# A change to a kernel

A Trainium2 kernel in Tile. Each change is traced through the code before it is run; then its result is given, and at the end why.

## The inputs

From the reference program:

~~~python
D_MODEL = 2048
BATCH = 1
SEQ = 256
DEPTH = 1
HGRN_WIDTH = D_MODEL // 2
HGRN_HEAD_DIM = 128
HGRN_HEADS = HGRN_WIDTH // HGRN_HEAD_DIM
CHUNK = 64
ATTN_WIDTH = D_MODEL - HGRN_WIDTH
ATTN_HEAD_DIM = 128
ATTN_HEADS = ATTN_WIDTH // ATTN_HEAD_DIM
ATTN_KV_HEADS = 2
KV_WIDTH = ATTN_KV_HEADS * ATTN_HEAD_DIM
WINDOW = 128
ATTN_BLOCK = 128
KEY_SPAN = ATTN_BLOCK + 2 * WINDOW
REL_BUCKETS = 32
REL_MAX_DIST = 128
D_FF = 5632
EPS = 1e-6
NEG_INF = -1e30
IN_SPLITS = (HGRN_WIDTH, HGRN_WIDTH, HGRN_WIDTH, HGRN_WIDTH, HGRN_WIDTH, ATTN_WIDTH, KV_WIDTH, KV_WIDTH)
IN_COLS = sum(IN_SPLITS)
kernel_name = "hymba_hgrn2_swa_macaron_sandwich"
_drawn_inputs = setup_inputs
def setup_inputs(seed: int = 0) -> dict:
    key = jax.random.key(seed)
    ks = jax.random.split(key, 20)
    f32 = jnp.float32
    def w(k, shape, fan_in):
        return jax.random.normal(k, shape, f32) * fan_in ** -0.5
    def gain(k, shape):
        return 1.0 + 0.02 * jax.random.normal(k, shape, f32)
    return {
        "x": jax.random.normal(ks[0], (BATCH, SEQ, D_MODEL), f32),
        "pre_norm_ffn1": gain(ks[1], (DEPTH, D_MODEL)),
        "post_norm_ffn1": gain(ks[2], (DEPTH, D_MODEL)),
        "w_ffn1_gate_up": w(ks[3], (DEPTH, D_MODEL, 2 * D_FF), D_MODEL),
        "w_ffn1_down": w(ks[4], (DEPTH, D_FF, D_MODEL), D_FF),
        "pre_norm_mix": gain(ks[5], (DEPTH, D_MODEL)),
        "post_norm_mix": gain(ks[6], (DEPTH, D_MODEL)),
        "w_mix_in": w(ks[7], (DEPTH, D_MODEL, IN_COLS), D_MODEL),
        "hgrn_lower_bounds_fwd": 0.1 * jax.random.normal(ks[8], (DEPTH + 1, HGRN_WIDTH), f32),
        "hgrn_lower_bounds_bwd": 0.1 * jax.random.normal(ks[9], (DEPTH + 1, HGRN_WIDTH), f32),
        "hgrn_out_norm": gain(ks[10], (DEPTH, HGRN_WIDTH)),
        "attn_sink": 0.5 * jax.random.normal(ks[11], (DEPTH, ATTN_HEADS), f32),
        "w_mix_out": w(ks[12], (DEPTH, HGRN_WIDTH + ATTN_WIDTH, D_MODEL), HGRN_WIDTH + ATTN_WIDTH),
        "pre_norm_ffn2": gain(ks[13], (DEPTH, D_MODEL)),
        "post_norm_ffn2": gain(ks[14], (DEPTH, D_MODEL)),
        "w_ffn2_gate_up": w(ks[15], (DEPTH, D_MODEL, 2 * D_FF), D_MODEL),
        "w_ffn2_down": w(ks[16], (DEPTH, D_FF, D_MODEL), D_FF),
        "rel_bias_table": 0.5 * jax.random.normal(ks[17], (REL_BUCKETS, ATTN_HEADS), f32),
    }
def setup_inputs(seed=0):
    import zlib
    import numpy as np
    out = dict(_drawn_inputs(seed))
    spreads = {}
    factors = {'post_norm_ffn1': 3.557,
     'post_norm_mix': 3.98,
     'hgrn_out_norm': 11.974,
     'attn_sink': 86.2,
     'pre_norm_ffn2': 17.918,
     'post_norm_ffn2': 96.523,
     'rel_bias_table': 2.712}
    for name, (base, spread) in spreads.items():
        noise = np.random.default_rng([zlib.crc32(name.encode()), seed]).standard_normal(out[name].shape)
        drawn = base * np.exp(spread * noise) if base else spread * noise
        out[name] = __import__('jax').numpy.asarray(drawn.astype(out[name].dtype))
    for name, factor in factors.items():
        out[name] = (out[name] * factor).astype(out[name].dtype)
    return out
~~~

## The kernel

This version passes the check below. Parts that the changes do not touch are left out, as marked.

~~~python
import math
from contextlib import ExitStack
import numpy as np
import concourse.bass as bass
import concourse.tile as tile
from concourse import mybir
from concourse.masks import make_identity
from concourse._compat import with_exitstack
F32 = mybir.dt.float32
F32R = mybir.dt.float32r
U8 = mybir.dt.uint8
I32 = mybir.dt.int32
BF16 = mybir.dt.bfloat16
AF = mybir.ActivationFunctionType
ALU = mybir.AluOpType
AX = mybir.AxisListType
P = 128
D = 2048
T = 256
DFF = 5632
KT = D // P
EPS = 1e-6
NEG = -1e30
CHUNK = 64
HEADS = 8
HD = 128
WINDOW = 128
REL_BUCKETS = 32
REL_MAX_DIST = 128
REL_W = 512
# ... lines 31 to 56 left out
):
    nc = tc.nc
    const = ctx.enter_context(tc.tile_pool(name="const", bufs=1))
    xp = ctx.enter_context(tc.tile_pool(name="xp", bufs=1))
    rawp = ctx.enter_context(tc.tile_pool(name="rawp", bufs=3))
    ringp = ctx.enter_context(tc.tile_pool(name="ringp", bufs=1))
    psum = ctx.enter_context(tc.tile_pool(name="psum", bufs=4, space=bass.MemoryType.PSUM))
    dram = ctx.enter_context(tc.tile_pool(name="dram", bufs=1, space=bass.MemoryType.DRAM))
    uid = [0]
    def nm(s):
        uid[0] += 1
        return f"{s}_{uid[0]}"
    def pa():
        return psum.tile([P, 512], F32, tag="pa", name=nm("pa"))
    def pb():
        return psum.tile([P, 512], F32, tag="pb", name=nm("pb"))
    def new_X():
        return xp.tile([P, 2, D], F32, tag="X", name=nm("X"))
    res = {"X": new_X()}
    def load_x(m, q, n=1):
        sl = slice(q * 512, (q + n) * 512)
        nc.sync.dma_start(res["X"][:, m, sl], x[0, m * P : (m + 1) * P, sl])
    warm = const.tile([P, 4], F32, tag="warm", name="warm")
    nc.vector.memset(warm, 0.0)
    nc.scalar.activation(warm, warm, AF.Silu)
    ident = const.tile([P, P], F32, tag="ident", name="ident")
    make_identity(nc, ident)
    ones = const.tile([P, P], F32, tag="ones", name="ones")
    nc.vector.memset(ones, 1.0)
    mhalf = const.tile([P, 4], F32, tag="mhalf", name="mhalf")
    nc.vector.memset(mhalf, -0.5)
    stat = ctx.enter_context(tc.tile_pool(name="stat", bufs=4))
    stat.tile([P, 104], F32, tag="line", name="line", bufs=1)
    def to_columns(srcs, tag, eng):
        rows = const.tile([P, P], F32, tag="rows", name=nm("rows"))
        r0 = 0
        for src in srcs:
            n = src.shape[0] // P
            eng.dma_start(rows[r0 : r0 + n, :], src.rearrange("(j p) -> j p", p=P))
            r0 += n
        cols = const.tile([P, r0], F32, tag=tag, name=tag)
        ps = pb()
        nc.tensor.transpose(ps[:, :r0], rows[:r0, :], ident[:r0, :r0])
        nc.vector.tensor_copy(cols, ps[:, :r0])
        return cols
    idle = stat.tile([P, 512], BF16, tag="jk", name="idle", bufs=1)
    nc.vector.memset(idle, 0.0)
    def busy(n):
        bank = pb()
        for i in range(n):
            nc.tensor.matmul(bank, idle[:, 0:P], idle, start=(i == 0), stop=(i == n - 1))
# ... lines 108 to 111 left out
    R = const.tile([P, T], F32, tag="R", name="R")
    scales = const.tile([P, 8], F32, tag="scales", name="scales")
    rs2, two, rest = (scales[:, 2 * i : 2 * i + 2] for i in range(3))
    RING = 5
    ring_h, ring_l = (
        ringp.tile([P, RING * 1024], F32R, tag=t, name=f"ring{t}") for t in "hl"
    )
    ring = [0]
    def places(n):
        out = []
        while n:
            at = ring[0] % RING
            some = min(n, RING - at)
            ring[0] += some
            n -= some
            cs = slice(at * 1024, (at + some) * 1024)
            out.append((ring_h[:, cs], ring_l[:, cs]))
        return out
    def load(src, between=None):
        raw = rawp.tile([P, 2048], F32, tag="raw", name=nm("raw"))
        if len(src.shape) == 4:
            dst = raw.rearrange("p (a n b) -> p a n b", a=src.shape[1], n=src.shape[2])
            parts = [(dst[:, a], src[:, a]) for a in range(src.shape[1])]
        else:
            parts = [(raw.rearrange("p (a b) -> p a b", a=src.shape[1]), src)]
        for i, (to, of) in enumerate(parts):
            if i and between:
                between()
            nc.sync.dma_start(to, of)
        return raw
    def split_load(src, pool=None, between=None):
        return split(load(src, between), pool)
    def split(raw, pool=None):
        if pool:
            hs, ls = zip(*(split_half(raw, i, pool) for i in range(2)))
            return hs, ls
        hs, ls = [], []
        n = 0
        for h, l in places(2):
            some = h.shape[1]
            part = raw[:, n : n + some]
            n += some
            for o in range(0, some, 1024):
                nc.scalar.copy(h[:, o : o + 1024], part[:, o : o + 1024])
                hs.append(h[:, o : o + 1024])
                ls.append(l[:, o : o + 1024])
            nc.vector.tensor_tensor(l, part, h.bitcast(F32), ALU.subtract)
        return hs, ls
    def split_half(raw, i, pool=None):
        part = raw[:, i * 1024 : (i + 1) * 1024]
        if pool:
            h, l = (pool.tile([P, 1024], F32R, tag=t, name=nm(t)) for t in "hl")
        else:
            [(h, l)] = places(1)
        split_act(h, l, part)
        return h, l
    def split_act(hi, lo, src):
        nc.scalar.copy(hi, src)
        nc.vector.tensor_tensor(lo, src, hi.bitcast(F32), ALU.subtract)
    def rsqrt_of(ssq, scale, eps):
        tot = stat.tile([P, 1], F32, tag="tot", name=nm("tot"))
        nc.vector.tensor_reduce(tot, ssq, axis=AX.X, op=ALU.add)
        v = stat.tile([P, 1], F32, tag="v", name=nm("v"))
        nc.vector.tensor_scalar(v, tot, scale, eps, ALU.mult, ALU.add)
        r = stat.tile([P, 1], F32, tag="r", name=nm("r"))
        nc.gpsimd.tensor_tensor(r, v, mhalf[:, 0:1], ALU.pow)
        return r
    far = {}
    shim = ctx.enter_context(tc.tile_pool(name="shim", bufs=1, side="right"))
    shim.tile([P, 104], F32, tag="shim", name="shim")
    def open_far(bufs):
        far["cm"] = tc.tile_pool(name=nm("far"), bufs=bufs, side="right", reuse_waits="tile")
        far["pool"] = far["cm"].__enter__()
    def close_far():
        far["cm"].__exit__(None, None, None)
    def new_xt():
        open_far(2)
        return [far["pool"].tile([P, 8, 2, T], F32R, tag="xt", name=nm("xt")) for _ in range(2)]
    def turn(m, q):
        bank = pa() if m == 0 else pb()
        for j in range(4):
            k = q * 4 + j
            nc.tensor.transpose(
                bank[:, j * P : (j + 1) * P], res["X"][:, m, k * P : (k + 1) * P], ident
            )
        return bank
    last = {}
    def take_views(m, q, gain, xt, bank, js=range(4)):
        for j in js:
            k = q * 4 + j
            src = bank[:, j * P : (j + 1) * P]
            hi, lo = (xt[k // 8][:, k % 8, i, m * P : (m + 1) * P] for i in range(2))
            yield src, gain[:, k : k + 1], hi, lo
    def take_hi(*a):
        for src, g, hi, lo in take_views(*a):
            last["act"] = nc.scalar.mul(hi, src, g)
    def take_lo(*a):
        for src, g, hi, lo in take_views(*a):
            nc.vector.scalar_tensor_tensor(
                lo, src, g, hi.bitcast(F32), ALU.mult, ALU.subtract
            )
    def take(*a):
        take_hi(*a)
        take_lo(*a)
    def pre_stats():
        with tc.issue_after(last["act"].ins):
            pre_stats_now()
    def pre_stats_now():
        for m in range(2):
            ssq = stat.tile([P, 4], F32, tag="ssq", name=nm("ssq"))
            for q in range(4):
                jk = stat.tile([P, 512], BF16, tag="jk", name=nm("jk"), bufs=1)
                nc.scalar.activation(
                    jk, res["X"][:, m, q * 512 : (q + 1) * 512], AF.Square, accum_out=ssq[:, q : q + 1]
                )
            r = rsqrt_of(ssq, 1.0 / D, EPS)
            last["rs2"] = nc.vector.tensor_copy(rs2[:, m : m + 1], r)
    def power_and_rest():
        for part, a, b in ((two, 0x7F800000, 0), (rest, 0x007FFFFF, 0x3F800000)):
            nc.vector.tensor_scalar(
                part.bitcast(I32), rs2.bitcast(I32), a, b, ALU.bitwise_and, ALU.bitwise_or
            )
    def spread(factor=rs2):
        ps = pb()
        for m in range(2):
            dg = stat.tile([P, P], F32, tag="dg", name=nm("dg"), bufs=2)
            nc.vector.tensor_scalar(dg, ident, factor[:, m : m + 1], None, ALU.mult)
            nc.tensor.matmul(ps[:, m * P : (m + 1) * P], ones, dg, start=True, stop=True)
        nc.vector.tensor_copy(R, ps[:, :T])
    def xcol(xt, k, part=None):
        t = xt[k // 8][:, k % 8]
        if part is None:
            return t.rearrange("p a t -> p (a t)")
        return t[:, part, :]
    def chunk_T(w, c0, kh, **kw):
        return split_load(
            w[kh * 1024 : (kh + 1) * 1024, c0 : c0 + 256].rearrange("(k p) c -> p k c", p=P),
            **kw,
        )
    def proj_T(*a, **kw):
        for _ in proj_T_pieces(*a, **kw):
            pass
    def proj_T_pieces(w, c0, xt, slot, khs=(0, 1), parts=None):
        for i, kh in enumerate(khs):
            hs, ls = parts[i] if parts else chunk_T(w, c0, kh)
            def weights(t, kk, f):
                o = (kk % 4) * 256 + f * P
                return t[kk // 4][:, o : o + P]
            def big(kk, f):
                k = kh * 8 + kk
                nc.tensor.matmul(
                    slot[f], weights(hs, kk, f), xcol(xt, k), start=(k == 0), stop=(k == KT - 1)
                )
            def small(kk, f):
                nc.tensor.matmul(
                    slot[f][:, 0:T],
                    weights(ls, kk, f),
                    xcol(xt, kh * 8 + kk, 0),
                    start=False,
                    stop=False,
                )
# ... lines 273 to 282 left out
        def __init__(self, w, c0, slot):
            self.w, self.c0, self.slot = w, c0, slot
        def load(self):
            raws = [load(source_N(self.w, self.c0, 512, kc)) for kc in range(2)]
            self.parts = [split(raws[0]), ([], [])]
            self.late = raws[1]
        def more(self, i):
            for part, of in zip(self.parts[1], split_half(self.late, i)):
                part.append(of)
        def pieces(self, m, xt):
            for k in range(8):
                hs, ls = self.parts[k // 4]
                products_N(xt, self.slot, m, k, hs[k % 4 // 2], ls[k % 4 // 2], k % 2 * 512, 512)
                if k % 2:
                    yield
    def source_N(w, c0, n, kc):
        kn = 2048 // n
        return w[kc * kn * P : (kc + 1) * kn * P, c0 : c0 + n].rearrange("(k p) c -> p k c", p=P)
    def products_N(xt, slot, m, k, h, l, o, n):
        xh = xcol(xt, k, 0)[:, m * P : (m + 1) * P]
        xl = xcol(xt, k, 1)[:, m * P : (m + 1) * P]
        dst = slot[m][:, 0:n]
        nc.tensor.matmul(dst, xh, h[:, o : o + n], start=(k == 0), stop=False)
        nc.tensor.matmul(dst, xh, l[:, o : o + n], start=False, stop=False)
        nc.tensor.matmul(dst, xl, h[:, o : o + n], start=False, stop=(k == KT - 1))
    def proj_N(w, c0, n, xt, slot, k0=0):
        kn = 2048 // n
        half = kn // 2
        for kc in range(k0 // kn, KT // kn):
            hs, ls = split_load(source_N(w, c0, n, kc))
            for m in range(2):
                for kk in range(kn):
                    i = kk // half
                    products_N(xt, slot, m, kc * kn + kk, hs[i], ls[i], kk % half * n, n)
    S3, S1, S2, S4 = range(4)
    def sums_of(u, w):
        nc.vector.tensor_tensor(
            w[:, 0:2, :], u[:, 0, :].rearrange("p (m t) -> p m t", m=2), u[:, :, P:T], ALU.subtract
        )
        nc.vector.tensor_tensor(w[:, S2, :], w[:, S1, :], u[:, 0, 0:P], ALU.subtract)
        nc.vector.tensor_tensor(w[:, S4, :], u[:, 1, 0:P], w[:, S2, :], ALU.add)
        return w
    class Blocks:
        AHEAD = False
        ahead = None
        def __init__(self, tiles, sums):
            self.tiles, self.sums = tiles, sums
        def begin(self, order, c=None):
            self.order, self.pos, self.seen = order, 0, {}
            self.c = c or [[pa(), pa()], [pb(), pb()]]
            self.p = None
            at = [i for i, u in enumerate(order) if u in self.sums]
            some = len(at)
            plain = len(order) - some
            self.after = at[-1] + 1 if at else len(order) - 1
            self.rest = 6 * (len(order) - self.after - 1)
            self.of = {}
            for i in range(4):
                self.of["p", i] = 3 * some
                self.of["c", i // 2, i % 2] = 6 * plain + (3 * some if i < 3 else 0)
        def bank(self, at):
            return self.p[at[1]] if at[0] == "p" else self.c[at[1]][at[2]]
        def three(self, at, ah, al, h, l):
            for lhs, rhs in ((ah, h), (ah, l), (al, h)):
                n = self.seen.get(at, 0) + 1
                self.seen[at] = n
                ends = self.of[at] - (self.rest if at[0] == "c" else 0)
                nc.tensor.matmul(
                    self.bank(at),
                    lhs,
                    rhs,
                    start=(n == 1),
                    stop=n in (ends, self.of[at]),
                    skip_group_check=n > ends,
                )
        def plain(self, u, hs, ls, m, n, k):
            a = self.tiles[u]
            ms = slice(m * P, (m + 1) * P)
            cs = slice(n * 512, (n + 1) * 512)
            self.three(("c", m, n), a[:, k, 0, ms], a[:, k, 1, ms], hs[k][:, cs], ls[k][:, cs])
        def seven(self, u, aside=None):
            self.left_early(u)
            raw = load(self.source(u))
            if aside:
                aside()
            b11, b12, b21, b22 = (raw[:, i * 512 : (i + 1) * 512] for i in range(4))
            four = raw.rearrange("p (i c) -> p i c", i=4)
            h, l = self.one_block()
            split_act(h, l, b11)
            nc.vector.tensor_tensor(
                four[:, 0:2], four[:, 0::3], four[:, 1:2].to_broadcast([P, 2, 512]), ALU.add
            )
            lower = split_half(raw, 1)
            nc.vector.tensor_tensor(b22, b11, b22, ALU.add)
            nc.vector.tensor_tensor(b21, b22, b21, ALU.add)
            if aside:
                aside()
            upper, last = zip(*split(raw))
            if not self.p:
                self.p = [pa(), pa(), pb(), pb()]
            a, w = self.tiles[u], self.left_sums(u)
            def lhs(k, m):
                return [a[:, k, i, m * P : (m + 1) * P] for i in range(2)]
            def summed(j):
                return [w[:, j, i, :] for i in range(2)]
            def rhs(two, n):
                return [x[:, n * 512 : (n + 1) * 512] for x in two]
            for at, left, right in (
                (("p", 0), lhs(0, 0), (h, l)),
                (("c", 0, 0), lhs(1, 0), rhs(lower, 0)),
                (("c", 0, 1), summed(S4), rhs(lower, 1)),
                (("p", 1), summed(S1), rhs(upper, 0)),
                (("p", 3), summed(S3), rhs(upper, 1)),
                (("p", 2), summed(S2), rhs(last, 1)),
                (("c", 1, 0), lhs(1, 1), rhs(last, 0)),
            ):
                self.three(at, *left, *right)
        def left_early(self, u):
            pass
# ... lines 402 to 415 left out
        def begin_next(self):
            if len(self.ahead) == 1:
                self.ahead.append(load(self.source(self.ahead[0])))
            else:
                self.ahead += split_half(self.ahead[1], 0)
        def work(self, upto):
            while self.pos < upto:
                u = self.order[self.pos]
# ... lines 424 to 445 left out
    class Pairs(Blocks):
        HELD = 2
        AHEAD = True
        def __init__(self, w, orders, tiles, sums, room, gain_src, stored=False):
            super().__init__(tiles, sums)
            self.stored, self.left = stored, {}
            self.w, self.orders = w, orders
            self.room, self.post, self.gain_src = room, None, gain_src
            self.ssq = [
                stat.tile([P, 4], F32, tag="ssqr", name=nm("ssqr"), bufs=2) for _ in range(2)
            ]
            self.y = {}
            open_far(2)
            self.run(0)
        def run(self, now):
            self.now = now
            self.begin(self.orders[now])
        def source(self, u):
            src = self.w[u * 2 * P : (u + 1) * 2 * P, self.now * 1024 : (self.now + 1) * 1024]
            return src.rearrange("(k p) c -> p k c", p=P)
        def left_sums(self, u):
            if u in self.left:
                return self.left.pop(u)
            w = far["pool"].tile(
                [P, 4, 2, P], F32R, tag="sp", name=nm("sp"), bufs=4 if self.stored else 2
            )
            if self.stored:
                nc.sync.dma_start(w.bitcast(F32), self.sums[u])
            else:
                split_act(w[:, :, 0, :], w[:, :, 1, :], self.sums[u])
            return w
        def left_early(self, u):
            if self.stored:
                self.left[u] = self.left_sums(u)
        def one_block(self):
            return (
                far["pool"].tile([P, 512], F32R, tag=t, name=nm(t)) for t in ("ha", "la")
            )
        def half_gain(self, pool):
            pg = pool.tile([P, 1024], F32, tag="pg", name=nm("pg"), bufs=1)
            cs = slice(self.now * 1024, (self.now + 1) * 1024)
            nc.sync.dma_start(pg, self.gain_src[0:1, cs].broadcast_to([P, 1024]))
            self.pg = pg
        def folded(self):
            if self.now == 0:
                wide = self.room.tile([P, 2, 512], F32, tag="sp", name=nm("y"), bufs=2)
                y = [
                    [
                        self.room.tile([P, 512], F32, tag="z", name=nm("y")),
                        self.room.tile([P, 512], F32, tag="s", name=nm("y")),
                    ],
                    [wide[:, i, :] for i in range(2)],
                ]
            else:
                t = self.post.tile([P, 2, 2, 512], F32, tag="tmp", name=nm("y"), bufs=1)
                y = [[t[:, m, n, :] for n in range(2)] for m in range(2)]
            for m in range(2):
                for n in range(2):
                    self.y[m, 2 * self.now + n] = y[m][n]
            return y
        def squares(self, m, n):
            jk = stat.tile([P, 512], BF16, tag="jk", name=nm("jk"), bufs=1)
            q = 2 * self.now + n
            nc.scalar.activation(
                jk, self.c[m][n], AF.Square, accum_out=self.ssq[m][:, q : q + 1]
            )
        def gains(self, m, n, dst=None):
            if dst is None:
                dst = self.y[m, 2 * self.now + n]
            nc.vector.tensor_tensor(
                dst, self.c[m][n], self.pg[:, n * 512 : (n + 1) * 512], ALU.mult
            )
        def first_run(self):
            self.work(len(self.orders[0]))
            for m in range(2):
                for n in range(2):
                    self.squares(m, n)
                    self.gains(m, n)
            self.run(1)
        def finish(self, mul, post, new_x=None, gain=None, lead=None):
            order = self.orders[1]
            n_order = len(order)
            self.post = post
            self.work(n_order - self.HELD)
            held = []
            for u in order[n_order - self.HELD :]:
                held.append((u, *split_load(self.source(u), post)))
            close_far()
            self.half_gain(post)
            if new_x:
                new_x()
            X = res["X"]
            if lead:
                lead.load()
            r = [None, None]
            y = self.y
            def products(m, n, part):
                for u, k, hs, ls in [
                    (u, k, hs, ls) for u, hs, ls in held for k in range(2)
                ][part]:
                    self.plain(u, hs, ls, m, n, k)
            def squares(m, n):
                self.squares(m, n)
                if n == 1:
                    r[m] = rsqrt_of(self.ssq[m], 1.0 / (D * mul * mul), EPS / (mul * mul))
            gains = self.gains
            def update(m, q):
                sl = slice(q * 512, (q + 1) * 512)
                nc.vector.scalar_tensor_tensor(
                    X[:, m, sl], y[m, q], r[m], X[:, m, sl], ALU.mult, ALU.add
                )
            def update_aside(m, q):
                sl = slice(q * 512, (q + 1) * 512)
                nc.scalar.mul(y[m, q], y[m, q], r[m])
                nc.gpsimd.tensor_tensor(X[:, m, sl], X[:, m, sl], y[m, q], ALU.add)
# ... lines 561 to 563 left out
                def store(m, q):
                    sl = slice(q * 512, (q + 1) * 512)
                    nc.sync.dma_start(out[0, m * P : (m + 1) * P, sl], X[:, m, sl])
                def in_place(n):
                    gains(1, n, dst=self.c[1][n])
                    y[1, 2 + n] = self.c[1][n]
# ... lines 570 to 593 left out
            banks = {}
            def turned(m, q):
                banks[m, q] = turn(m, q)
            def hi(m, q):
                take_hi(m, q, gain, xt, banks[m, q])
            def lo(m, q):
                take_lo(m, q, gain, xt, banks[m, q])
# ... lines 601 to 614 left out
                def took(m, q):
                    hi(m, q)
                    lo(m, q)
# ... lines 618 to 645 left out
    def post_pool():
        return tc.tile_pool(name=nm("post"), bufs=4, reuse_waits="tile")
    def halves_sum(z, banks):
        for f in range(2):
            nc.scalar.copy(z[:, f, :], banks[f][:, T : 2 * T])
            nc.vector.tensor_tensor(z[:, f, :], banks[f][:, 0:T], z[:, f, :], ALU.add)
    def bcR():
        return R[:, None, :].to_broadcast([P, 2, T])
    NG = DFF // 512
    NU = DFF // 256
    LATE = 8
    MIXED_IN = (1, 3, 5)
    MIXED = (*range(0, 18, 2), 20, 21)
    def pair_of(xt, u):
        return xt[u // 4][:, u % 4 * 2 : u % 4 * 2 + 2]
    class Gated(Blocks):
        def __init__(self, w, c):
            super().__init__({}, {})
            self.w = w.rearrange("(k p) (n c) -> p k n c", p=P, n=2)
            self.group(0, c)
        def group(self, g, c=None):
            self.g = g
            self.begin(range(KT // 2), c)
        def source(self, u):
            return self.w[:, 2 * u : 2 * u + 2, :, self.g * 512 : (self.g + 1) * 512]
        def left_sums(self, u):
            return self.sums[u]
        def one_block(self):
            self.blocks.reverse()
            return self.blocks[0]
        def see(self, xt):
            for u in range(KT // 2):
                self.tiles[u] = pair_of(xt, u)
        def load(self):
            raws = [load(self.source(u)) for u in range(2)]
            self.parts = [split(raws[0]), ([], [])]
            self.late = raws[1]
        def more(self, i):
            for part, of in zip(self.parts[1], split_half(self.late, i)):
                part.append(of)
        def piece(self, u, k, m):
            for n in range(2):
                self.plain(u, *self.parts[u], m, n, k)
        def pieces(self, m, xt):
            self.see(xt)
            for u in range(2):
                for k in range(2):
                    self.piece(u, k, m)
                    yield
            self.pos = 2
    def ffn(gated, w_dn, post_gain, again, gain=None, lead=None, aside=None):
        with ExitStack() as st:
            work = st.enter_context(tc.tile_pool(name=nm("wk"), bufs=1, reuse_waits="tile"))
            late = st.enter_context(tc.tile_pool(name=nm("hl"), bufs=LATE, reuse_waits="tile"))
            early_cm = tc.tile_pool(name=nm("he"), bufs=NU - LATE, reuse_waits="tile")
            early = early_cm.__enter__()
            hts, sums = [], {}
            rooms = []
            def room_for(tag):
                return work.tile([P, 512], F32, tag=tag, name=nm(tag))
            def where_X_was(i):
                if not rooms:
                    t = xp.tile([P, 4, 1024], F32R, tag="X", name=nm("rooms"))
                    rooms.extend(t[:, i] for i in range(4))
                return rooms[i]
            def even(u):
                x = gated.tiles[u].rearrange("p k i t -> p (k i) t")
                nc.vector.tensor_tensor(
                    x, x.bitcast(F32), R[:, None, :].to_broadcast([P, 4, T]), ALU.mult
                )
                if u in MIXED_IN:
                    x = gated.tiles[u].bitcast(F32)
                    whole = room_for("z").rearrange("p (k t) -> p k t", k=2)
                    nc.vector.tensor_tensor(whole, x[:, :, 0, :], x[:, :, 1, :], ALU.add)
                    ws = sums_of(whole, room_for("s").rearrange("p (j t) -> p j t", j=4))
                    if MIXED_IN.index(u) == 2:
                        w = where_X_was(1).rearrange("p (j i t) -> p j i t", j=4, i=2)
                    else:
                        w = work.tile([P, 4, 2, P], F32R, tag="sp", name=nm("xs"), bufs=2)
                    split_act(w[:, :, 0, :], w[:, :, 1, :], ws)
                    gated.sums[u] = w
            def folded():
                a, b = room_for("z"), room_for("s")
                return [[a, b], [a, b]]
            gated.folded = folded
            def units(c, scale):
                zs = []
                for m in range(2):
                    z = room_for("zs"[m])
                    nc.scalar.activation(z, c[m][0], AF.Silu, scale=scale[:, m : m + 1])
                    nc.vector.scalar_tensor_tensor(
                        z, c[m][1], scale[:, m : m + 1], z, ALU.mult, ALU.mult
                    )
                    zs.append(z)
                yield
                for j in range(2):
                    bank = (pa, pb)[j]()
                    for i in range(2):
                        for m in range(2):
                            o = i * T + m * P
                            k = 2 * j + i
                            nc.tensor.transpose(
                                bank[:, o : o + P], zs[m][:, k * P : (k + 1) * P], ident
                            )
                    g = len(hts)
                    u = bank.rearrange("p (k t) -> p k t", k=2)
                    if g in MIXED:
                        u = room_for("z").rearrange("p (k t) -> p k t", k=2)
                        nc.scalar.copy(u.rearrange("p k t -> p (k t)"), bank)
                    pool = early if g < NU - LATE else late
                    ht = pool.tile([P, 2, 2, T], F32R, tag="ht", name=nm("ht"))
                    split_act(ht[:, :, 0, :], ht[:, :, 1, :], u)
                    hts.append(ht)
                    if g in MIXED:
                        ws = sums_of(u, room_for("s").rearrange("p (j t) -> p j t", j=4))
                        w = where_X_was(0).rearrange("p (j i t) -> p j i t", j=4, i=2)
                        split_act(w[:, :, 0, :], w[:, :, 1, :], ws)
                        sums[g] = dram.tile([P, 4, 2, P], F32, tag=f"ss{g}", name=nm("ss"))
                        nc.gpsimd.dma_start(sums[g], w.bitcast(F32))
                yield
            pre_stats()
            waiting = None
            for g in range(NG):
                if g:
                    gated.group(g)
                for u in range(gated.pos, KT // 2):
                    gated.work(u + 1)
                    if g == 0:
                        if u == 4:
# ... lines 775 to 778 left out
                        if u == 5 and aside:
                            aside()
                        if u == 6:
                            gated.blocks = [
                                tuple(where_X_was(2 + i)[:, o : o + 512] for o in (0, 512))
                                for i in range(2)
                            ]
                    if waiting and u == 0:
                        next(waiting)
                waiting = units(gated.c, rest if g else rs2)
                next(waiting)
            close_far()
            orders = [
                [1, 3, 0, 5, 2, 4, 7, 6, 8, 9, 10, 11, 12, 13, 14, 15, 16, 20, 17, 21, 18, 19],
                [1, 0, 2, 3, 4, 5, 6, 14, 7, 8, 9, 10, 16, 11, 12, 13, 20, 21, 15, 17, 18, 19],
            ]
            sums.update((u, None) for u in MIXED if u not in sums)
            rows = Pairs(w_dn, orders, hts, sums, work, post_gain, stored=True)
            rows.half_gain(far["pool"])
            rows.work(1)
            next(waiting)
            rows.first_run()
            rows.work(NU - 4)
            early_cm.__exit__(None, None, None)
            post = st.enter_context(post_pool())
            return rows.finish(
                mul=0.5, post=post, new_x=again, gain=gain and gain(), lead=lead
            )
    def two_banks():
        return [[pa(), pa()], [pb(), pb()]]
    gated = Gated(w_ffn1_gate_up[0], two_banks())
    xt = new_xt()
    gated.see(xt)
    with tc.manual_schedule():
        banks = {}
        def turned(*at):
            banks[at] = turn(*at)
        def taken(m, q, js=range(4)):
            take(m, q, gain1, xt, banks[m, q], js)
        raw = rawp.tile([P, 2048], F32, tag="raw", name=nm("raw"))
        first = gated.source(0)
        def arrive(i):
            nc.sync.dma_start(raw[:, i * 512 : (i + 1) * 512], first[:, i // 2, i % 2])
        [(h, l)] = places(1)
        def half(i):
            cs = slice(i * 512, (i + 1) * 512)
            split_act(h[:, cs], l[:, cs], raw[:, cs])
        def piece(m, n):
            gated.plain(0, [h], [l], m, n, 0)
# ... lines 828 to 833 left out
        load_x(1, 1)
        raws = [load(gated.source(1))]
        load_x(0, 2, 2)
        load_x(1, 2, 2)
# ... lines 838 to 851 left out
        gated.parts = {0: (hs, ls)}
# ... lines 853 to 855 left out
        gated.parts[1] = split(raws[0])
# ... lines 857 to 860 left out
        for k in range(2):
            for m in range(2):
                gated.piece(1, k, m)
        gated.parts[2] = split(raws[1])
        for k in range(2):
            for m in range(2):
                gated.piece(2, k, m)
                turned(m, 2 + k)
        for q in (2, 3):
            for m in range(2):
                taken(m, q)
        gated.pos = 3
    later = {}
    def spread_bias():
        tab = stat.tile([REL_BUCKETS, HEADS], F32, tag="tab", name="tab", bufs=1)
        nc.gpsimd.dma_start(tab, rel_bias_table)
        rows = rawp.tile([P, 2048], F32, tag="raw", name="bias_rows")
        oh = rows[0:REL_BUCKETS, 0:REL_W]
        ng = rows[0:HEADS, REL_W : 2 * REL_W]
        vec = rows[0:HEADS, 2 * REL_W : 3 * REL_W]
        nc.gpsimd.dma_start(oh, onehot)
        nc.gpsimd.dma_start(ng, negwin)
        bps = pb()
        nc.tensor.matmul(bps[0:HEADS, :], tab, oh, start=True, stop=True)
        nc.vector.tensor_tensor(vec, bps[0:HEADS, :], ng, ALU.add)
        row = dram.tile([HEADS, REL_W], F32, tag="row", name="row")
        nc.gpsimd.dma_start(row, vec)
        later["flat"] = row.rearrange("a r -> (a r)")
    def other_vectors():
# ... lines 890 to 902 left out
        )
    def again_from(src):
        def again():
            res["X"] = new_X()
            for m in range(2):
                nc.sync.dma_start(res["X"][:, m, :], src[m * P : (m + 1) * P, :])
        return again
# ... lines 910 to 921 left out
    with ExitStack() as s2:
        keepy = s2.enter_context(tc.tile_pool(name="keepy", bufs=1, reuse_waits="tile"))
        mid_cm = tc.tile_pool(name="mid", bufs=1, reuse_waits="tile")
        mid = mid_cm.__enter__()
        scanm = mid.tile([P, 512], BF16, tag="scanm", name="scanm")
# ... lines 927 to 929 left out
        trif = mid.tile([P, 512], F32, tag="q", name="trif")
        nc.sync.dma_start(trif, trimask)
        tri = mid.tile([P, 512], U8, tag="tri", name="tri")
        nc.gpsimd.tensor_copy(tri, trif)
        sink = mid.tile([P, HEADS], F32, tag="sink", name="sink")
        nc.sync.dma_start(sink, attn_sink[0:1, :].broadcast_to([P, HEADS]))
        lbm = mid.tile([P, 16], F32, tag="lbm", name="lbm")
        e0 = mid.tile([P, 16], F32, tag="e0", name="e0")
        e1 = mid.tile([P, 16], F32, tag="e1", name="e1")
        lb = mid.tile([P, 16], F32, tag="lb", name="lb")
        oml = mid.tile([P, 16], F32, tag="oml", name="oml")
        def lower_bounds():
            l0, l1 = cols[:, 32:48], cols[:, 48:64]
            nc.vector.tensor_tensor(lbm, l0, l1, ALU.max)
            nc.vector.tensor_tensor(e0, l0, lbm, ALU.subtract)
            nc.vector.tensor_tensor(e1, l1, lbm, ALU.subtract)
            nc.scalar.activation(e0, e0, AF.Exp)
            nc.scalar.activation(e1, e1, AF.Exp)
            nc.vector.tensor_tensor(e1, e0, e1, ALU.add)
            nc.vector.reciprocal(e1, e1)
            nc.vector.tensor_tensor(lb, e0, e1, ALU.mult)
            nc.vector.tensor_scalar(oml, lb, -1.0, 1.0, ALU.mult, ALU.add)
        w_in = w_mix_in[0]
        vh = mid.tile([P, 2, 1024], F32, tag="vh", name="vh")
# ... lines 954 to 965 left out
        def side_step(pieces=1):
            wait[0] -= pieces
            while side and wait[0] <= 0:
                n = next(side[0], None)
                if n is None:
                    side.pop(0)
                else:
                    wait[0] = n
        def side_finish(gen):
            while gen in side:
                side_step(100)
        def headpair(c0, tag, bufs=1, aside=None, backwards=False):
# ... lines 978 to 982 left out
            z = mid.tile([P, 2, T], F32, tag=tag, name=nm(tag), bufs=bufs)
            halves_sum(z, sl)
            if backwards:
                y = mid.tile([P, 2, T], F32, tag="ot", name=nm(tag), bufs=2)
# ... lines 987 to 997 left out
        va = mid.tile([P, 2, 256], F32, tag="va", name="va")
# ... lines 999 to 1002 left out
        keep = [mid.tile([P, 2, 2, P], F32, tag=f"keep{j}", name=f"keep{j}") for j in range(2)]
# ... lines 1004 to 1007 left out
        LAG_AT, LAG_NORM, LAG_SOFTMAX, LAG_LAST, LAG_PT = 3, 7, 22, 14, 4
        def hgrn_dir(hp, z, q, d):
# ... lines 1010 to 1014 left out
            k = mid.tile([P, 2, T], F32, tag="k", name=nm("k"))
# ... lines 1016 to 1018 left out
            cum = mid.tile([P, 512], F32, tag=f"cum{d}", name=nm("cum"))
# ... lines 1020 to 1027 left out
            dm = mid.tile([P, 512], F32, tag="dm", name=nm("dm"))
# ... lines 1029 to 1032 left out
            qd = mid.tile([P, 512], F32, tag=f"qd{d}", name=nm("qd"))
            nc.scalar.activation(qd, dm, AF.Exp)
            kd = mid.tile([P, 512], F32, tag=f"kd{d}", name=nm("kd"))
# ... lines 1036 to 1040 left out
            kx = mid.tile([P, 2, P], F32, tag=f"kx{d}", name=nm("kx"))
            qx = mid.tile([P, 2, P], F32, tag=f"qx{d}", name=nm("qx"))
# ... lines 1043 to 1054 left out
        def hgrn_heads(hp, fw, bw, ot):
            ats = []
            for j in range(2):
# ... lines 1058 to 1073 left out
                at = mid.tile([P, 4, P], F32, tag="at", name=nm("at"), bufs=2)
# ... lines 1075 to 1093 left out
            on = mid.tile([P, 2, 2, P], F32, tag="on", name=nm("on"))
            nc.scalar.activation(on, o4, AF.Square)
            ssq = stat.tile([P, 4], F32, tag="ssq", name=nm("ssqo"))
# ... lines 1097 to 1100 left out
            rr = stat.tile([P, 4], F32, tag="rr", name=nm("rr"))
# ... lines 1102 to 1113 left out
        def gated(hp, ot, gen):
            g = headpair(4096 + hp * 256, "g")
            side_finish(gen)
            sg = mid.tile([P, 2, T], F32, tag="on", name=nm("sg"))
# ... lines 1118 to 1124 left out
            t = keepy.tile([P, 2, 2, T], F32R, tag=f"yt{hp}", name=nm("yh"))
# ... lines 1126 to 1128 left out
        def windows(flat, off):
            return bass.AP(flat.tensor, flat.offset + off, [[1, P], [1, T]])
        def attention(hp, q):
            kv = hp // 2
            sc = mid.tile([P, 4, T], F32, tag="sc", name=nm("sc"))
            for j in range(2):
                h = hp * 2 + j
                bias = mid.tile([P, 2, T], F32, tag="bias", name=nm("bias"))
# ... lines 1137 to 1157 left out
            mx = stat.tile([P, 4], F32, tag="mx", name=nm("mx"))
            nc.vector.tensor_reduce(mx, sc, axis=AX.X, op=ALU.max)
            es = stat.tile([P, 4], F32, tag="es", name=nm("es"))
# ... lines 1161 to 1177 left out
            sm = stat.tile([P, 4], F32, tag="sm", name=nm("sm"))
# ... lines 1179 to 1188 left out
            pt = mid.tile([P, 2, 2, T], F32, tag="sc", name=nm("pt"))
# ... lines 1190 to 1212 left out
            t = keepy.tile([P, 2, 2, T], F32R, tag=f"yt{4 + hp}", name=nm("ya"))
            a = av.rearrange("p (j t) -> p j t", j=2)
            if hp < 2:
                a = mid.tile([P, 2, T], F32, tag="bias", name=nm("av"))
                nc.scalar.copy(a.rearrange("p j t -> p (j t)"), av)
                room = keepy.tile([P, 4, P], F32, tag=f"sy{hp}", name=nm("sy"))
# ... lines 1219 to 1223 left out
        for hp in range(4):
# ... lines 1225 to 1236 left out
            ot = mid.tile([P, 2, T], F32, tag="ot", name=nm("ot"), bufs=2)
# ... lines 1238 to 1247 left out
        yroom = s2.enter_context(tc.tile_pool(name="yroom", bufs=1, reuse_waits="tile"))
        orders = [[0, 1, 4, 6, 5, 7, 2, 3], [0, 4, 1, 5, 6, 7, 2, 3]]
        rows = Pairs(w_mix_out[0], orders, yt, ysums, yroom, post_norm_mix)
# ... lines 1251 to 1253 left out
        gated = Gated(w_ffn2_gate_up[0], two_banks())
        rows.finish(mul=1.0, post=post, gain=gain2, lead=gated)
    kept = dram.tile([T, D], F32, tag="kept", name="kept")
# ... lines 1257 to 1259 left out
def _rel_buckets(rel):
    nb = REL_BUCKETS // 2
    max_exact = nb // 2
    bucket = (rel > 0).astype(np.int32) * nb
    n = np.abs(rel)
    large = max_exact + (
        np.log(np.maximum(n, 1) / max_exact) / np.log(REL_MAX_DIST / max_exact) * (nb - max_exact)
    ).astype(np.int32)
    large = np.minimum(large, nb - 1)
    return bucket + np.where(n < max_exact, n, large).astype(np.int32)
def _shape_constants():
    rel = np.arange(REL_W) - 255
    inside = np.abs(rel) <= WINDOW
    onehot = np.zeros((REL_BUCKETS, REL_W), np.float32)
    onehot[_rel_buckets(rel)[inside], np.arange(REL_W)[inside]] = 1.0
    negwin = np.broadcast_to(np.where(inside, 0.0, NEG).astype(np.float32), (HEADS, REL_W))
    s = np.arange(P)[:, None]
    c = np.arange(P)[None, :]
    fwd = s <= c
    bwd = s >= c
    tri = np.stack([fwd, bwd, fwd, bwd], axis=1).reshape(P, 4 * P).astype(np.float32)
    return {"onehot": onehot, "negwin": np.ascontiguousarray(negwin), "trimask": tri}
_INS = [
# ... lines 1283 to 1301 left out
_OUTS = [((1, T, D), "float32")]
def kernel(**inputs):
# ... lines 1304 to 1312 left out
    for name, a in data.items():
        arrays[f"in_{name}_dram"] = a
        args.append(nc.dram_tensor(f"in_{name}_dram", a.shape, _mybir.dt.from_np(a.dtype), kind="ExternalInput").ap())
    for i, (shape, dtype) in enumerate(_OUTS):
        dt = _mybir.dt.from_np(_np.dtype(dtype))
        args.append(nc.dram_tensor(f"out_{i}_dram", shape, dt, kind="ExternalOutput").ap())
# ... lines 1319 to 1324 left out
~~~

## The check

Each version is built for the chip and then run in the instruction-level simulator with its race detector on. The run must end, and the outputs must be finite and agree with the reference within bounds. A version can fail by a data race, a semaphore race, a deadlock, NaN or inf, wrong values, a read of memory that it has not written, or a refusal by the build. The simulator fills memory that was never written with NaN and refuses most reads of bytes that still belong to an earlier tile. Tile gives a tile its slot at its first write; tiles of one tag take their slots in the order in which the code first writes them, while other ready work may be reordered; a deadlock over slots is found when the kernel is built.

## Change 1, to the kernel above

~~~diff
--- before.py
+++ after.py
@@ -58,7 +58,7 @@
     nc = tc.nc
     const = ctx.enter_context(tc.tile_pool(name="const", bufs=1))
     xp = ctx.enter_context(tc.tile_pool(name="xp", bufs=1))
-    rawp = ctx.enter_context(tc.tile_pool(name="rawp", bufs=3))
+    rawp = ctx.enter_context(tc.tile_pool(name="rawp", bufs=1))
     ringp = ctx.enter_context(tc.tile_pool(name="ringp", bufs=1))
     psum = ctx.enter_context(tc.tile_pool(name="psum", bufs=4, space=bass.MemoryType.PSUM))
     dram = ctx.enter_context(tc.tile_pool(name="dram", bufs=1, space=bass.MemoryType.DRAM))
@@ -127,13 +127,19 @@
             cs = slice(at * 1024, (at + some) * 1024)
             out.append((ring_h[:, cs], ring_l[:, cs]))
         return out
+    raws = [rawp.tile([P, 2048], F32, tag=f"raw{i}", name=f"raw{i}") for i in range(3)]
+    def new_raw():
+        raws.append(raws.pop(0))
+        return raws[-1]
     def load(src, between=None):
-        raw = rawp.tile([P, 2048], F32, tag="raw", name=nm("raw"))
+        raw = new_raw()
         if len(src.shape) == 4:
             dst = raw.rearrange("p (a n b) -> p a n b", a=src.shape[1], n=src.shape[2])
             parts = [(dst[:, a], src[:, a]) for a in range(src.shape[1])]
         else:
-            parts = [(raw.rearrange("p (a b) -> p a b", a=src.shape[1]), src)]
+            n = src.shape[1]
+            dst = raw.rearrange("p (a b) -> p a b", a=n)
+            parts = [(dst[:, a : a + n // 2], src[:, a : a + n // 2]) for a in (0, n // 2)]
         for i, (to, of) in enumerate(parts):
             if i and between:
                 between()
@@ -360,6 +366,8 @@
             ms = slice(m * P, (m + 1) * P)
             cs = slice(n * 512, (n + 1) * 512)
             self.three(("c", m, n), a[:, k, 0, ms], a[:, k, 1, ms], hs[k][:, cs], ls[k][:, cs])
+        def one_block(self):
+            return (part[:, 0:512] for part in places(1)[0])
         def seven(self, u, aside=None):
             self.left_early(u)
             raw = load(self.source(u))
@@ -488,14 +496,11 @@
             self.pg = pg
         def folded(self):
             if self.now == 0:
-                wide = self.room.tile([P, 2, 512], F32, tag="sp", name=nm("y"), bufs=2)
-                y = [
-                    [
-                        self.room.tile([P, 512], F32, tag="z", name=nm("y")),
-                        self.room.tile([P, 512], F32, tag="s", name=nm("y")),
-                    ],
-                    [wide[:, i, :] for i in range(2)],
+                wide = [
+                    self.room.tile([P, 2, 512], F32, tag="sp", name=nm("y"), bufs=3)
+                    for _ in range(2)
                 ]
+                y = [[t[:, i, :] for i in range(2)] for t in wide]
             else:
                 t = self.post.tile([P, 2, 2, 512], F32, tag="tmp", name=nm("y"), bufs=1)
                 y = [[t[:, m, n, :] for n in range(2)] for m in range(2)]
@@ -533,6 +538,7 @@
             close_far()
             self.half_gain(post)
             if new_x:
+                raws.pop()
                 new_x()
             X = res["X"]
             if lead:
@@ -665,14 +671,11 @@
             self.group(0, c)
         def group(self, g, c=None):
             self.g = g
-            self.begin(range(KT // 2), c)
+            self.begin([0, 2, 1, 4, 3, 5, 6, 7] if g == 1 else range(KT // 2), c)
         def source(self, u):
             return self.w[:, 2 * u : 2 * u + 2, :, self.g * 512 : (self.g + 1) * 512]
         def left_sums(self, u):
             return self.sums[u]
-        def one_block(self):
-            self.blocks.reverse()
-            return self.blocks[0]
         def see(self, xt):
             for u in range(KT // 2):
                 self.tiles[u] = pair_of(xt, u)
@@ -702,11 +705,12 @@
             hts, sums = [], {}
             rooms = []
             def room_for(tag):
-                return work.tile([P, 512], F32, tag=tag, name=nm(tag))
+                o = "zs".index(tag) * 512
+                return where_X_was(1)[:, o : o + 512]
             def where_X_was(i):
                 if not rooms:
-                    t = xp.tile([P, 4, 1024], F32R, tag="X", name=nm("rooms"))
-                    rooms.extend(t[:, i] for i in range(4))
+                    t = xp.tile([P, 4, 1024], F32, tag="X", name=nm("rooms"))
+                    rooms.extend([t[:, 0], t[:, 1], t[:, 2:4].rearrange("p a b -> p (a b)")])
                 return rooms[i]
             def even(u):
                 x = gated.tiles[u].rearrange("p k i t -> p (k i) t")
@@ -718,10 +722,7 @@
                     whole = room_for("z").rearrange("p (k t) -> p k t", k=2)
                     nc.vector.tensor_tensor(whole, x[:, :, 0, :], x[:, :, 1, :], ALU.add)
                     ws = sums_of(whole, room_for("s").rearrange("p (j t) -> p j t", j=4))
-                    if MIXED_IN.index(u) == 2:
-                        w = where_X_was(1).rearrange("p (j i t) -> p j i t", j=4, i=2)
-                    else:
-                        w = work.tile([P, 4, 2, P], F32R, tag="sp", name=nm("xs"), bufs=2)
+                    w = work.tile([P, 4, 2, P], F32R, tag="sp", name=nm("xs"), bufs=3)
                     split_act(w[:, :, 0, :], w[:, :, 1, :], ws)
                     gated.sums[u] = w
             def folded():
@@ -738,8 +739,8 @@
                     )
                     zs.append(z)
                 yield
-                for j in range(2):
-                    bank = (pa, pb)[j]()
+                turned = [pa(), pb()]
+                for j, bank in enumerate(turned):
                     for i in range(2):
                         for m in range(2):
                             o = i * T + m * P
@@ -747,6 +748,7 @@
                             nc.tensor.transpose(
                                 bank[:, o : o + P], zs[m][:, k * P : (k + 1) * P], ident
                             )
+                for bank in turned:
                     g = len(hts)
                     u = bank.rearrange("p (k t) -> p k t", k=2)
                     if g in MIXED:
@@ -759,9 +761,9 @@
                     if g in MIXED:
                         ws = sums_of(u, room_for("s").rearrange("p (j t) -> p j t", j=4))
                         w = where_X_was(0).rearrange("p (j i t) -> p j i t", j=4, i=2)
-                        split_act(w[:, :, 0, :], w[:, :, 1, :], ws)
+                        split_act(w[:, :, 0, :].bitcast(F32R), w[:, :, 1, :].bitcast(F32R), ws)
                         sums[g] = dram.tile([P, 4, 2, P], F32, tag=f"ss{g}", name=nm("ss"))
-                        nc.gpsimd.dma_start(sums[g], w.bitcast(F32))
+                        nc.gpsimd.dma_start(sums[g], w)
                 yield
             pre_stats()
             waiting = None
@@ -779,17 +781,14 @@
                         if u == 5 and aside:
                             aside()
                         if u == 6:
-                            gated.blocks = [
-                                tuple(where_X_was(2 + i)[:, o : o + 512] for o in (0, 512))
-                                for i in range(2)
-                            ]
+                            raws.append(where_X_was(2))
                     if waiting and u == 0:
                         next(waiting)
                 waiting = units(gated.c, rest if g else rs2)
                 next(waiting)
             close_far()
             orders = [
-                [1, 3, 0, 5, 2, 4, 7, 6, 8, 9, 10, 11, 12, 13, 14, 15, 16, 20, 17, 21, 18, 19],
+                [1, 3, 0, 5, 2, 7, 4, 9, 6, 11, 8, 10, 13, 12, 15, 14, 16, 17, 20, 21, 18, 19],
                 [1, 0, 2, 3, 4, 5, 6, 14, 7, 8, 9, 10, 16, 11, 12, 13, 20, 21, 15, 17, 18, 19],
             ]
             sums.update((u, None) for u in MIXED if u not in sums)
@@ -815,7 +814,7 @@
             banks[at] = turn(*at)
         def taken(m, q, js=range(4)):
             take(m, q, gain1, xt, banks[m, q], js)
-        raw = rawp.tile([P, 2048], F32, tag="raw", name=nm("raw"))
+        raw = new_raw()
         first = gated.source(0)
         def arrive(i):
             nc.sync.dma_start(raw[:, i * 512 : (i + 1) * 512], first[:, i // 2, i % 2])
@@ -874,7 +873,7 @@
     def spread_bias():
         tab = stat.tile([REL_BUCKETS, HEADS], F32, tag="tab", name="tab", bufs=1)
         nc.gpsimd.dma_start(tab, rel_bias_table)
-        rows = rawp.tile([P, 2048], F32, tag="raw", name="bias_rows")
+        rows = new_raw()
         oh = rows[0:REL_BUCKETS, 0:REL_W]
         ng = rows[0:HEADS, REL_W : 2 * REL_W]
         vec = rows[0:HEADS, 2 * REL_W : 3 * REL_W]
~~~

### Trace

1. Hunks in order.
- `rawp` goes from bufs=3 to bufs=1.
- `raws` holds three fixed tiles, tags raw0..raw2, each [128, 2048] F32. `new_raw` rotates the list named `raws`. `load` uses it and splits 3-D sources into two DMAs.
- `Blocks.one_block` is added and takes a ring place from `places(1)`.
- `Pairs.folded` now uses two "sp" tiles with bufs=3.
- `finish` gets `raws.pop()` before `new_x()`.
- `Gated.group` uses order [0,2,1,4,3,5,6,7] for g == 1. `Gated.one_block` is removed.
- `room_for` returns slices of `where_X_was(1)`. The rooms tile (tag "X") becomes F32 with three views: [128,1024], [128,1024], [128,2048].
- `even` always takes an "sp" tile with bufs=3.
- `units` does all transposes into `turned = [pa(), pb()]` first, then the splits. `w` is bitcast to F32R at the write.
- At g == 0, u == 6, `raws.append(where_X_was(2))` replaces `gated.blocks`.
- First down-projection order changes.
- The manual section and `spread_bias` take `new_raw()`.

2. The name `raws`. Is the list that `new_raw` rotates always the three-tile list? `new_raw` is a nested function with no local `raws`, so it reads the kernel body's variable through the closure. The kernel body holds an unchanged line inside `with tc.manual_schedule():`, namely `raws = [load(gated.source(1))]`. A `with` block opens no scope, so this line is in the kernel function body and rebinds the same variable. `Gated.load` and the class at `def load(self)` also assign `raws`, but those are method locals and do not touch it.

3. The rotation by hand. Start: [raw0, raw1, raw2]. `raw = new_raw()` gives raw0 and the list [raw1, raw2, raw0]. `load(gated.source(1))` gives raw1. The assignment then makes `raws = [raw1]`, a list of one. raw0 survives only under the name `raw`, and raw2 is never reachable again.

4. The second entry. `gated.parts[2] = split(raws[1])` is printed, so the passing code adds a second entry in left-out lines 838 to 860; that line is not printed. The printed rules still fix what any `load` returns from here on. With the list [raw1], `raws.append(raws.pop(0))` leaves [raw1] and returns raw1. So any load made between the rebinding and the second entry writes source(2) into raw1. An appended result gives [raw1, raw1]. The diff does not touch those lines, and the printed first entry comes from `load`.

5. Does source(1) get consumed before raw1 is overwritten? `gated.parts[1] = split(raws[0])` is at line 856, `split(raws[1])` at line 864. If the second load lies in lines 838 to 851, the DMA of source(2) precedes `split(raws[0])` in code order. Tile then orders a write after write on raw1 and puts the split after both. `parts[1]` would hold weight rows 512..767 in place of rows 256..511, and `gated.piece(1, k, m)` would multiply xt columns k = 2, 3 by the wrong rows for group 0. All bytes are written and finite, so the effect is wrong values with no race. If the load lies in lines 857 to 860, the order is right and only the depth shrinks. The indexing `raws[0]`, `raws[1]` fits a load ahead, but the position is not printed.

6. Later loads with list [raw1, raw1]. Every `new_raw` returns raw1 until g == 0, u == 6. `aside()` at u == 5 may be `spread_bias`, whose `rows` is then raw1 as well. Its writes and reads are consecutive in code, so it does no harm unless a loaded chunk is pending. After u == 6 the list is [raw1, raw1, room2], and loads cycle raw1, raw1, room2. `raws.append` inside `ffn` has no local binding, so it reaches the same list.

7. Where two raw chunks are live. `begin_next` does `self.ahead.append(load(...))` and later `split_half(self.ahead[1], 0)`, so a chunk waits unsplit while other work runs; `work` is partly left out. `Gated.load` loads two chunks before splitting: `raws = [load(self.source(u)) for u in range(2)]`, then `split(raws[0])`. The proj_N lead class does the same. Two consecutive `new_raw` results that are both raw1 make `split(raws[0])` read the second chunk.

8. `raws.pop()` in `finish` for FFN1. It removes the last element, which is the tile handed out most recently. In the intended four-entry list that is room2 only if the load count since u == 6 is a multiple of 4. In the actual three-entry list it is room2 only if the count is a multiple of 3. Loads after the append: u = 7 of g = 0 gives 1, groups 1..10 give 80, two runs of 22 units give 44, a total of 125 if each unit loads once. The u == 6 append comes after `gated.work(7)`, so u = 7 is still to load. 125 mod 4 = 1, which does not match the intended design, so one load is prefetched or skipped in left-out lines, giving 124. With 124 mod 3 = 1 (or 125 mod 3 = 2), the last element is raw1: the list [raw1, raw1, room2] rotated once is [raw1, room2, raw1], and twice is [room2, raw1, raw1]. The pop then removes a raw1 and room2 stays in the list.

9. Consequence of room2 staying. `new_x()` allocates a new tile on tag "X" in `xp` with bufs=1, and its DMA needs the rooms tile released. Release depends on all accessors of that tile. Later loads keep writing room2: with list [raw1, room2], `lead.load()` follows right after `new_x()`, and every second load of the mixer uses it. Those later loads feed projections that need `xt`, built from the updated X by `update` and `turn`. For example the mixer's proj_T chunk in room2 is split into ring places, which wait on matmuls that read xt. So the rooms tile's release waits on work that needs the new X, and the new X's first write waits on that release. This is a slot cycle on tag "X", found when the kernel is built.

10. Remaining places. Rooms as F32 with F32R bitcast writes are SBUF operands for ScalarE and VectorE, and the GpSimd DMA is now F32 to F32. `units` finishes all eight transposes of zs before `room_for("z")` is overwritten, which the split loop secures. The 3-D `load` split has n = 2, 4 or 8, so halves are whole. The first rooms write moves earlier, from `even(5)` to `even(1)`, after `pre_stats` and all `turn` reads of X in code order. The "sp" growth is 4 KiB, offset by the 2 KiB "z" and "s" tiles. The new order is a permutation of 0..21.

11. Weighing. The rebinding in step 2 is certain. It makes wrong values likely at run time (steps 5 and 7). The pop in step 8 was tuned to a four-entry cycle; under the three-entry cycle both plausible counts, 124 and 125, leave room2 in the list. The slot cycle of step 9 then arises at build, before any value is compared. The exact count rests partly on left-out lines, and a count divisible by 3 would leave wrong values as the failure. The forecast is a deadlock over the "X" slot.

Verdict before the run: it deadlocks (chance of passing: 6 in 100).

### Result

The version deadlocked.

~~~text
DeadlockException: Deadlock detected!
Tile X_291_5018 (needed by I-5019, InstDMACopy from kernel.py::907) is waiting for a slot of tag 'X' of pool 'xp' (bufs=1); all of that tag's slots are held by rooms_46_449.
If the tiles on a line above must be live at the same time, raise bufs= for their tag or give some of them another tag.
  line 1318, in kernel: with _tile.TileContext(nc) as tc:
~~~

## Trying a fix

Steps 2, 8 and 9 found it: the rebound `raws` makes `raws.pop()` miss the rooms view. The message shows rooms_46_449 holding the one "X" slot that X_291_5018 needs. A separate list name and removal by identity supply both repairs, whatever the load count.

~~~diff
--- before.py
+++ after.py
@@ -128,8 +128,8 @@
             out.append((ring_h[:, cs], ring_l[:, cs]))
         return out
-    raws = [rawp.tile([P, 2048], F32, tag=f"raw{i}", name=f"raw{i}") for i in range(3)]
+    raw_tiles = [rawp.tile([P, 2048], F32, tag=f"raw{i}", name=f"raw{i}") for i in range(3)]
     def new_raw():
-        raws.append(raws.pop(0))
-        return raws[-1]
+        raw_tiles.append(raw_tiles.pop(0))
+        return raw_tiles[-1]
     def load(src, between=None):
         raw = new_raw()
@@ -539,5 +539,5 @@
             self.half_gain(post)
             if new_x:
-                raws.pop()
+                raw_tiles[:] = [t for t in raw_tiles if t is not last["room"]]
                 new_x()
             X = res["X"]
@@ -782,5 +782,6 @@
                             aside()
                         if u == 6:
-                            raws.append(where_X_was(2))
+                            last["room"] = where_X_was(2)
+                            raw_tiles.append(last["room"])
                     if waiting and u == 0:
                         next(waiting)
~~~

The manual section can no longer shrink the rotation, and no load after `new_x()` can receive the rooms view, so its release no longer waits on the new X. No space is added. The remaining risk is a second fault hidden by the build stop, likely in the smaller room for "z" and "s", the reordered sums or the left-out loads. Those printed paths look ordered, so a pass is likely. Chance of passing: 80 in 100.

The patched version passed the check.

The patched version passes the check, so the patch cures the fault; it was not run on a chip. It gives up no part of the change. The rename and the filter were not run separately. "the rebound `raws` makes `raws.pop()` miss" is unproven: the 125 loads counted in step 8, with `work` partly left out, miss in four entries too. "smaller room" is false: `room_for` still gives 512 columns.

## Why change 1 failed

The rule is that a tile of a bufs=1 tag takes its slot only once the previous tile's last use is over, and a view in a rotation counts as a use at each load. In the kernel before the change the printed uses of the rooms views were `gated.blocks` and the split sums, all before `finish`, and `load` took fresh "raw" tiles, so no load after `new_x()` could touch them. There `raws` was also only the manual section's list. The change made both the name and the position of the last entry matter.

On a chip. The build stops while the instructions are being ordered, so no program exists and nothing reaches a chip.

The trace in hindsight. Steps 8 and 9 decided it: the positional pop leaving the rooms view in the list, and the cycle on tag "X". The rebinding of step 2 is real, but it is not shown to be needed for the deadlock. Step 8's "two runs of 22 units give 44" holds, so 125 stands if each unit loads once; `work` is partly left out. Its correction to 124 was a guess about left-out lines. At 125 the pop would miss the rooms view in the intended four-entry list as well, since 125 mod 4 = 1. Step 9's "list [raw1, room2]" holds for 124; for 125 it is [room2, raw1]. Steps 4 and 5 rested on left-out lines. The wrong values that steps 5 and 7 expect were never observed, since the build stopped first, and the patched version passes.

To carry over. When a change adds a list read through a closure, search the enclosing function for later assignments to that name. When a view of a bufs=1 tile joins a rotation, check that it is out of the rotation before the next tile of that tag is written. Removal by position does this only if the number of turns is right; removal by identity does not depend on that number.
